# A change to a kernel

A Trainium2 kernel in Tile. Each change is traced through the code before it is run; then its result is given, and at the end why.

## The inputs

From the reference program:

~~~python
D_MODEL = 1024
BATCH = 1
SEQ = 512
DEPTH = 2
GRID_W = 64
CTX_LEN = 256
N_HEADS = 16
HEAD_DIM = D_MODEL // N_HEADS
NA_ROWS = 8
NA_COLS = 16
CONV_WIDTH = 3
FFN_HIDDEN = -(-8 * D_MODEL // (3 * 256)) * 256
EPS = 1e-6
NEG_INF = -1e30
kernel_name = "hybrid_conv_natten_prefix_dit"
_drawn_inputs = setup_inputs
def setup_inputs(seed: int = 0) -> dict:
    key = jax.random.key(seed)
    ks = jax.random.split(key, 18)
    D = D_MODEL
    n_conv = (DEPTH + 1) // 2
    n_attn = DEPTH // 2
    def nrm(k, shape):
        return jax.random.normal(k, shape, jnp.float32)
    def lin(k, shape, fan_in, gain=1.0):
        return nrm(k, shape) * (gain * fan_in ** -0.5)
    def norm_gain(k, shape):
        return 1.0 + 0.05 * nrm(k, shape)
    return {
        "x": nrm(ks[0], (BATCH, SEQ, D)),
        "c": nrm(ks[1], (BATCH, D)),
        "ctx": nrm(ks[2], (BATCH, CTX_LEN, D)),
        "c_ctx": nrm(ks[3], (D,)),
        "w_ada": lin(ks[4], (DEPTH, D, 6 * D), D, 0.5),
        "b_ada": 0.02 * nrm(ks[5], (DEPTH, 6 * D)),
        "norm_mix": norm_gain(ks[6], (DEPTH, D)),
        "norm_ffn": norm_gain(ks[7], (DEPTH, D)),
        "conv_w_in": lin(ks[8], (n_conv, D, 3 * D), D),
        "conv_w": lin(ks[9], (n_conv, CONV_WIDTH, D), CONV_WIDTH),
        "conv_w_out": lin(ks[10], (n_conv, D, D), D),
        "attn_w_qkv": lin(ks[11], (n_attn, D, 3 * D), D),
        "attn_q_norm": norm_gain(ks[12], (n_attn, HEAD_DIM)),
        "attn_k_norm": norm_gain(ks[13], (n_attn, HEAD_DIM)),
        "attn_rpb": 0.02 * nrm(ks[14], (n_attn, N_HEADS, 2 * NA_ROWS - 1, 2 * NA_COLS - 1)),
        "attn_w_out": lin(ks[15], (n_attn, D, D), D),
        "ffn_w_in": lin(ks[16], (DEPTH, D, 2 * FFN_HIDDEN), D),
        "ffn_w_out": lin(ks[17], (DEPTH, FFN_HIDDEN, D), FFN_HIDDEN),
    }
def setup_inputs(seed=0):
    import zlib
    import numpy as np
    out = dict(_drawn_inputs(seed))
    spreads = {}
    factors = {'ctx': 2.89, 'norm_ffn': 2.809, 'attn_q_norm': 8.0, 'attn_k_norm': 8.0, 'attn_rpb': 200.0}
    for name, (base, spread) in spreads.items():
        noise = np.random.default_rng([zlib.crc32(name.encode()), seed]).standard_normal(out[name].shape)
        drawn = base * np.exp(spread * noise) if base else spread * noise
        out[name] = __import__('jax').numpy.asarray(drawn.astype(out[name].dtype))
    for name, factor in factors.items():
        out[name] = (out[name] * factor).astype(out[name].dtype)
    return out
~~~

## The kernel

This version passes the check below. Parts that the changes do not touch are left out, as marked.

~~~python
from contextlib import ExitStack, nullcontext
import numpy as np
import concourse.bass as bass
import concourse.tile as tile
from concourse import mybir
from concourse._compat import with_exitstack
F32 = mybir.dt.float32
F32R = mybir.dt.float32r
AF = mybir.ActivationFunctionType
ALU = mybir.AluOpType
AX = mybir.AxisListType
P = 128
D = 1024
KT = D // P
NX = 512
NC = 256
NH = 16
HD = 64
HID = 2816
HT = HID // P
EPS = 1e-6
BIG = 1e30
V_BADA, V_NMIX, V_NFFN, V_CONV, V_C, V_CC, V_QN, V_KN = 0, 96, 112, 128, 152, 160, 168, 169
V_N = 170
C_ID, C_IND, C_SEL, C_MASK = 0, 128, 160, 288
MASK_AT = {0: (0, 192), 1: (192, 256), 2: (192, 256), 3: (448, 192)}
C_N = C_MASK + 640
# ... lines 28 to 38 left out
    attn_w_qkv: bass.AP,
    rpb: bass.AP,
    attn_w_out: bass.AP,
    ffn_w_in: bass.AP,
    ffn_w_out: bass.AP,
    outT: bass.AP,
):
    nc = tc.nc
    const = ctx.enter_context(tc.tile_pool(name="const", bufs=1))
    xr = ctx.enter_context(tc.tile_pool(name="xr", bufs=1))
    hx = ctx.enter_context(tc.tile_pool(name="hx", bufs=1))
    wp = ctx.enter_context(tc.tile_pool(name="wp", bufs=3))
    nrm = ctx.enter_context(tc.tile_pool(name="nrm", bufs=2))
    psum = ctx.enter_context(tc.tile_pool(name="psum", bufs=1, space=bass.MemoryType.PSUM))
    rings, turn = {}, {}
    def deal(**uses):
        rings.clear()
        rings.update(uses)
    def bank(use, name):
        ring = rings[use]
        turn[use] = turn.get(use, -1) + 1
        return psum.tile([P, 512], F32, name=name, tag=f"b{ring[turn[use] % len(ring)]}")
    vt = const.tile([P, V_N], F32, name="vt")
    nc.sync.dma_start(out=vt, in_=vec)
    ct = const.tile([P, C_N], F32, name="ct")
    nc.scalar.dma_start(out=ct[:, :C_MASK], in_=cst[:, :C_MASK])
    ident = ct[:, C_ID:C_ID + P]
    ind = ct[:, C_IND:C_IND + 32]
    sel = const.tile([P, P], F32R, name="sel")
    nc.vector.tensor_copy(out=sel, in_=ct[:, C_SEL:C_SEL + P])
    ones = const.tile([P, 32], F32, name="ones")
    nc.vector.memset(ones, 1.0)
    ones2 = const.tile([P, 2, 32], F32, name="ones2")
    nc.vector.memset(ones2, 0.0)
    nc.vector.memset(ones2[:, 0, 0:1], 1.0)
    nc.vector.memset(ones2[:, 1, 1:2], 1.0)
    eps = const.tile([P, 1], F32, name="eps")
    nc.vector.memset(eps, EPS)
    pick = const.tile([P, 4, P], F32, name="pick")
    nc.gpsimd.memset(pick, 0.0)
    for j in range(4):
        nc.gpsimd.memset(pick[32 * j:32 * j + 1, j, :], 1.0)
    cs = const.tile([P, KT, 32], F32, name="cs")
    nc.vector.memset(cs, 0.0)
    nc.scalar.activation(out=cs[:, :, 0], in_=vt[:, V_C:V_C + KT], func=AF.Silu)
    nc.scalar.activation(out=cs[:, :, 1], in_=vt[:, V_CC:V_CC + KT], func=AF.Silu)
    mod = [const.tile([P, 2, 48], F32, name=f"mod{i}") for i in range(2)]
    gains = {(0, 0): const.tile([P, 2, KT], F32, name="gain00")}
    x_t = [xr.tile([P, NX], F32, name=f"x{f}") for f in range(KT)]
    cc = [xr.tile([P, NX], F32, name=f"c{f}", tag=f"o{f}") for f in range(KT // 2)]
    c_t = [cc[f % 4][:, f // 4 * NC:(f // 4 + 1) * NC] for f in range(KT)]
    class Group:
        def __init__(self, key, tiles, cond, c0, n):
            self.key, self.cond, self.c0, self.n = key, cond, c0, n
            self.tiles = [t[:, c0:c0 + n] for t in tiles]
        def of(self, operand):
            return [[t[:, self.c0:self.c0 + self.n] for t in part] for part in operand]
    X, C = Group("x", x_t, 0, 0, NX), Group("c", c_t, 1, 0, NC)
    XA, XB = Group("x", x_t, 0, 0, NX // 2), Group("x", x_t, 0, NX // 2, NX // 2)
    FULL = {"x": X, "c": C}
    def in_order(inst):
        return tc.keep_in_program_order(inst)
    def load_set():
        return tc.keep_in_program_order(nc.scalar.add_instruction(mybir.InstLoadActFuncSet(
            name=nc.get_next_instruction_name(), engine=mybir.EngineType.Activation, act_func_set_id=6)))
    def behind(inst, prev):
        tc.add_manual_dep(inst, prev.name, mybir.DependencyInfo(
            mybir.DependencyClass.NoSync, mybir.DependencyReason.DATA), reason="order")
    def split(hi, lo, src, after=None, ordered=False):
        pinned = in_order if ordered else lambda m: m
        a = pinned(nc.scalar.copy(out=hi, in_=src))
        b = pinned(nc.vector.tensor_tensor(out=lo, in0=src, in1=hi.bitcast(F32), op=ALU.subtract))
        for m, prev in zip((a, b), after or ()):
            behind(m.ins, prev)
        return a.ins, b.ins
    hold = {}
    class Stream:
        def __init__(self, items, ahead=1):
            self.items, self.ahead, self.i, self.done, self.blocks = items, ahead, 0, [], {}
            self.hold = dict(hold)
            hold.clear()
        def _emit(self):
            key, half, src, nk, wide = self.items[len(self.done)]
            if key not in self.blocks:
                raw = wp.tile([P, 2048], F32, name="raw", tag="raw")
                raw_v = raw[:, :nk * wide].rearrange("p (k c) -> p k c", k=nk)
                nc.sync.dma_start(out=raw_v, in_=src)
                self.blocks = {k: v for k, v in self.blocks.items() if k[0] == key[0]}
                self.blocks[key] = raw_v
            s = self.blocks[key][:, :, half * P:(half + 1) * P]
            wh = wp.tile([P, 8 * P], F32R, name="wh", tag="wh")
            wl = wp.tile([P, 8 * P], F32R, name="wl", tag="wl")
            wh_v = wh[:, :nk * P].rearrange("p (k c) -> p k c", k=nk)
            wl_v = wl[:, :nk * P].rearrange("p (k c) -> p k c", k=nk)
            split(wh_v, wl_v, s, self.hold.get(len(self.done)))
            self.done.append([(wh_v[:, k, :], wl_v[:, k, :]) for k in range(nk)])
        def next(self):
            while len(self.done) < min(len(self.items), self.i + 1 + self.ahead):
                self._emit()
            w = self.done[self.i]
            self.done[self.i] = None
            self.i += 1
            return w
    def block(key, w, r0, nk, c0):
        src = w[r0:r0 + nk * P, c0:c0 + 256].rearrange("(k p) c -> p k c", p=P)
        return [(key, half, src, nk, 256) for half in range(2)]
    def single(key, w, r0, nk, c0):
        return [(key, 0, w[r0:r0 + nk * P, c0:c0 + P].rearrange("(k p) c -> p k c", p=P), nk, P)]
    def mm3_steps(outs, ws, hi, lo, step=0, first=True, last=True):
        nk = len(hi)
        for k in range(nk):
            for i, (part, src) in enumerate(((0, hi), (1, hi), (0, lo)) if len(outs) > 1 else ((0, hi), (0, lo), (1, hi))):
                for ps, w in zip(outs, ws):
                    m = nc.tensor.matmul(ps, w[k][part], src[k], start=(first and k == i == 0),
                                         stop=(last and k == nk - 1 and i == 2))
                    if mm3_steps.pin or mm3_steps.pin_all:
                        in_order(m)
                        mm3_steps.pin = False
                    if k == i == 0:
                        mm3_steps.begun.append(m.ins)
                    mm3_steps.last = m.ins
            if step and k % step == step - 1 and k < nk - 1:
                yield k
    mm3_steps.begun, mm3_steps.pin, mm3_steps.pin_all = [], False, False
    def mm3(outs, ws, hi, lo, hooks=None, first=True, last=True):
        mm3_steps.begun = []
        for k in mm3_steps(outs, ws, hi, lo, 1 if hooks else 0, first, last):
            if hooks and k in hooks:
                hooks[k]()
                mm3_steps.pin = True
    class Ada:
        def __init__(self, pool):
            self.pool = pool
            self.steps = [(i, q, half) for i in range(2) for q in range(4 if i == 0 else 0, 12) for half in range(2)]
            self.pos, self.todo = 0, None
        def first_load(self, k0, n, part):
            nk = 8 // n
            raw = wp.tile([P, 2048], F32, name="raw", tag="raw")
            raw = raw.rearrange("p (k w c) -> p k w c", k=nk, w=2)
            for w in range(2):
                c0 = w * D + k0 * P
                in_order(nc.sync.dma_start(
                    out=raw[:, :, w, :], in_=w_ada[0, part * nk * P:(part + 1) * nk * P, c0:c0 + n * P].rearrange(
                        "(k p) c -> p k c", p=P)))
            return raw
        def first_sum(self, n, part, raw):
            nk, wd = 8 // n, n // 2 * P
            if part == 0:
                self.ps = bank("ada", "ada_ps")
            for j in range(4):
                for k in range(part * nk, part * nk + nk):
                    kk = k - part * nk
                    in_order(nc.tensor.matmul(
                        self.ps[32 * j:32 * j + 32, :wd], cs[:, k, :], raw[:, kk, j // 2, j % 2 * wd:(j % 2 + 1) * wd],
                        start=(k == 0), stop=(k == KT - 1)))
        def first_finish(self, k0, n):
            wd = n // 2 * P
            row = nrm.tile([P, 512], F32, name="row", tag="row", bufs=1)
            nc.scalar.copy(out=row[:, :wd], in_=self.ps[:, :wd])
            tp = bank("ada", "ada_tp")
            for s in range(n // 2):
                in_order(nc.tensor.transpose(out=tp[:, s * P:(s + 1) * P], in_=row[:, s * P:(s + 1) * P],
                                             identity=ident))
            tv = tp[:, :wd].rearrange("p (s w j m) -> p w j s m", s=n // 2, w=2, j=2)
            def cols(v):
                return v.rearrange("p (w k) -> p w k", w=2)[:, :, k0:k0 + n].rearrange("p w (j s) -> p w j s", j=2)
# ... lines 205 to 210 left out
        def step(self, n=1):
            for _ in range(n):
                if self.pos < len(self.steps):
                    self._step(*self.steps[self.pos])
                    self.pos += 1
        def _step(self, i, q, half):
            raw = wp.tile([P, 2048], F32, name="raw", tag="raw")
# ... lines 218 to 221 left out
            if half == 0:
                self.flush()
                self.acc = [self.pool.tile([P, 512], F32, name=f"aa{c}", tag=f"aa{c}", bufs=1) for c in range(1 + both)]
            for kk in range(4):
                k = half * 4 + kk
                for c in range(1 + both):
# ... lines 228 to 237 left out
                    else:
                        pr = nrm.tile([P, 512], F32, name="pr", tag="t")
                        nc.scalar.activation(out=pr, in_=raw[:, kk, :], func=AF.Copy, scale=w)
                        nc.gpsimd.tensor_tensor(out=acc, in0=acc, in1=pr, op=ALU.add)
            if half == 0:
                return
            self.todo = (i, q, both, self.acc)
        def flush(self):
# ... lines 246 to 252 left out
            for c in range(1 + both):
                nc.tensor.matmul(self.ps[32 * j:32 * j + 32, :], ones2[:, c, :], accs[c],
                                 start=(c == 0), stop=(c == both))
            if j == 3:
                self.finish(i, q // 4)
        def finish(self, i, g):
            row = nrm.tile([P, 512], F32, name="row", tag="row", bufs=1)
            nc.vector.tensor_copy(out=row, in_=self.ps)
            tp = bank("ada", "ada_tp")
            for s in range(4):
                nc.tensor.transpose(out=tp[:, s * P:(s + 1) * P], in_=row[:, s * P:(s + 1) * P], identity=ident)
            tv = tp.rearrange("p (s j m) -> p j s m", s=4, j=4)
            ba = vt[:, V_BADA + i * 48 + g * 16:V_BADA + i * 48 + g * 16 + 16].rearrange("p (j s) -> p j s", j=4)
# ... lines 266 to 274 left out
            gt = const.tile([P, 2, KT], F32, name=f"gain{i}{which}")
# ... lines 276 to 280 left out
    def modv(i, cond, which, f):
        return mod[i][:, cond, which * 8 + f:which * 8 + f + 1]
    def newton(v, y):
        nc.vector.tensor_tensor(out=v, in0=v, in1=y, op=ALU.mult)
        nc.vector.scalar_tensor_tensor(out=v, in0=v, scalar=-0.5, in1=y, op0=ALU.mult, op1=ALU.mult)
        return nc.vector.scalar_tensor_tensor(out=y, in0=v, scalar=1.5, in1=y, op0=ALU.add, op1=ALU.mult)
    def rsqrt(v, y):
        nc.scalar.activation(out=y, in_=v, func=AF.Ln)
        nc.scalar.activation(out=y, in_=y, func=AF.Exp, scale=-0.5)
        newton(v, y)
    def operand(key):
        n = FULL[key].n
        return [[hx.tile([P, n], F32R, name=f"h{key}{part}{f}", tag=f"h{key}{part}{f}") for f in range(KT)]
                for part in "hl"]
    class Norm:
        def __init__(self, grp, i, which, slot, apart=1):
            self.grp, self.i, self.which, self.slot, self.apart, self.parts = grp, i, which, slot, apart, []
            self.a = nrm.tile([P, grp.n], F32, name=f"acc{slot}", tag=f"acc{slot}", bufs=1)
            self.bc, self.done = None, {}
        def square(self, f, eng):
            src, n = self.grp.tiles[f], self.grp.n
            if f == 0 and eng is nc.vector:
                eng.tensor_tensor(out=self.a, in0=src, in1=src, op=ALU.mult)
                return
            if f == 0:
                nc.scalar.activation(out=self.a, in_=src, func=AF.Square)
                return
            sq = nrm.tile([P, NX], F32, name="sq", tag="sq")[:, :n]
            if f == 1 and eng is nc.vector:
                eng.tensor_tensor(out=sq, in0=src, in1=src, op=ALU.mult)
            else:
                nc.scalar.activation(out=sq, in_=src, func=AF.Square)
            if f < KT - self.apart:
                eng.tensor_tensor(out=self.a, in0=self.a, in1=sq, op=ALU.add)
            else:
                self.parts.append(sq)
        def stats(self, use="mm", ordered=True, urgent=False):
            ch = self.grp.n // 4
            v = nrm.tile([P, P], F32, name="v", tag="v", bufs=1)[:, :ch]
            self.y = nrm.tile([P, P], F32, name="y", tag="y", bufs=1)[:, :ch]
            with tc.high_priority() if urgent else nullcontext():
                st = bank(use, "st")
                for p, part in enumerate([self.a] + self.parts):
                    for j in range(4):
                        m = nc.tensor.matmul(st[32 * j:32 * j + 32, 0:ch], ones, part[:, j * ch:(j + 1) * ch],
                                             start=(p == 0), stop=(p == self.apart))
                        if ordered:
                            tc.keep_in_program_order(m)
                nc.vector.tensor_scalar(out=v, in0=st[:, 0:ch], scalar1=1.0 / D, scalar2=EPS,
                                        op0=ALU.mult, op1=ALU.add)
                nc.scalar.activation(out=self.y, in_=st[:, 0:ch], func=AF.Ln, scale=1.0 / D, bias=eps)
                e = nc.scalar.activation(out=self.y, in_=self.y, func=AF.Exp, scale=-0.5)
                self.ready = (e.ins, newton(v, self.y).ins)
        def spread(self, use="mm", ordered=True):
            ch = self.grp.n // 4
            self.bc = bank(use, "bc")
            for j in range(4):
                m = nc.tensor.matmul(self.bc[:, j * ch:(j + 1) * ch], pick[:, j, :], self.y, start=True, stop=True)
                if ordered:
                    tc.keep_in_program_order(m)
        def apply(self, out, use="mm", ordered=True, urgent=False, tiles=range(KT)):
            grp, i, which = self.grp, self.i, self.which
            n, cond = grp.n, grp.cond
            his, los = grp.of(out)
            with tc.high_priority() if urgent else nullcontext():
                if self.bc is None:
                    self.spread(use, ordered)
                bc = self.bc
                for f in tiles:
                    t = nrm.tile([P, NX], F32, name="t", tag="t")[:, :n]
                    sh = modv(i, cond, 3 * which, f)
                    nc.vector.scalar_tensor_tensor(out=t, in0=grp.tiles[f], scalar=gains[(i, which)][:, cond, f:f + 1],
                                                   in1=bc[:, :n], op0=ALU.mult, op1=ALU.mult)
                    a = nc.scalar.activation(out=his[f], in_=t, func=AF.Identity, bias=sh)
                    b = nc.vector.scalar_tensor_tensor(out=los[f], in0=t, scalar=sh, in1=his[f].bitcast(F32),
                                                       op0=ALU.add, op1=ALU.subtract)
                    self.done[f] = (a.ins, b.ins)
    def residual_tile(i, gate, f, grp, w, src, norm, hooks=None):
        hi, lo = grp.of(src)
        ps = bank("mm", "ps")[:, :grp.n]
        mm3([ps], [w], hi, lo, hooks)
        residual_add(i, gate, f, grp, ps, norm)
    def residual_add(i, gate, f, grp, ps, norm):
        nc.vector.scalar_tensor_tensor(out=grp.tiles[f], in0=ps, scalar=modv(i, grp.cond, gate, f),
                                       in1=grp.tiles[f], op0=ALU.mult, op1=ALU.add)
        if norm is not None:
            norm.square(f, nc.gpsimd)
    def residual(stream, i, gate, groups, srcs, norms=None, out=None, use="ada"):
        tail = 2 if len(groups) == 2 and norms else 0
        ws = {}
        for f in range(KT):
            ws[f] = stream.next()
            for g, grp in enumerate(groups):
                if g == 0 or f < KT - tail:
                    residual_tile(i, gate, f, grp, ws[f], srcs[g], norms and norms[g])
        if not tail:
            return
        mm3_steps.pin_all = True
        for f, hooks in ((KT - 2, {5: lambda: norms[0].stats(use, urgent=True)}), (KT - 1, {3: lambda: norms[0].spread(use)})):
            residual_tile(i, gate, f, groups[1], ws[f], srcs[1], norms[1], hooks)
        mm3_steps.pin_all = False
        norms[0].apply(out, use, urgent=True)
        hold.update({1: norms[0].ready, 2: norms[0].done[3]})
    def swiglu(tmp, ap_, i, groups, hs, chunks, ada=None, begin=None, norms=None, out=None, end=None, begin_norm=None):
        w_in, w_out = ffn_w_in[i], ffn_w_out[i]
# ... lines 386 to 396 left out
        def gate(g, pg, pu, srcs):
            n = groups[g].n
            sg = tmp.tile([P, NX], F32, name="sg", tag="ta")[:, :n]
            nc.scalar.activation(out=sg, in_=pg[:, :n], func=AF.Silu)
            nc.vector.tensor_tensor(out=sg, in0=pu[:, :n], in1=sg, op=ALU.mult)
            ah = ap_.tile([P, n], F32R, name=f"ah{g}", tag=f"ah{g}")
            al = ap_.tile([P, n], F32R, name=f"al{g}", tag=f"al{g}")
            split(ah, al, sg)
            srcs[g][0].append(ah)
            srcs[g][1].append(al)
        for ci, n_t in enumerate(chunks):
            srcs = [([], []) for _ in groups]
            tt = 0
            if ci == 0 and begin is not None:
                ws = [st.next() for _ in range(2)]
                pss, prev = {}, {}
                def in_turn(g):
                    for m in mm3_steps.begun if g in prev else ():
                        behind(m, prev[g])
                    prev[g] = mm3_steps.last
                for g, sub, hooks, hooks3 in begin:
# ... lines 418 to 423 left out
                    for part in (((0, 1),) if hooks else ((0,), (1,))):
                        mm3([pss[g][p][:, c0:c1] for p in part], [ws[p] for p in part], *sub.of(hs[g]), hooks)
                    mm3_steps.pin_all = False
                    in_turn(g)
                    if c1 == groups[g].n:
# ... lines 429 to 465 left out
    with ExitStack() as l0:
        tmp = l0.enter_context(tc.tile_pool(name="tmp0", bufs=2))
        ap0 = l0.enter_context(tc.tile_pool(name="ap0", bufs=8))
# ... lines 469 to 473 left out
        for pr in range(1, KT // 2):
            c, u, b = [block((pr, part), w_in, 0, KT, part * D + pr * 256) for part in (1, 2, 0)]
            items += [c[0], u[0], b[0], c[1], u[1], b[1]]
        for pr in range(KT // 2):
# ... lines 478 to 482 left out
        def conv(g, grp, f, pc, pu, pb):
            n, pad = grp.n, 8 if g == 0 else 1
            cg = tmp.tile([P, NX], F32, name="cg", tag="ta")[:, :n]
            nc.scalar.copy(out=cg, in_=pc)
            z = tmp.tile([P, NX + 16], F32, name="z", tag="tb")[:, :n + 2 * pad]
            nc.vector.tensor_tensor(out=z[:, pad:pad + n], in0=pu, in1=cg, op=ALU.mult)
            nc.gpsimd.memset(z[:, 0:1], 0.0)
            nc.gpsimd.memset(z[:, n + 2 * pad - 1:n + 2 * pad], 0.0)
            if g == 0:
                nc.gpsimd.tensor_copy(out=z[:, 1:8], in_=z[:, pad + n - 8:pad + n - 1])
                nc.gpsimd.tensor_copy(out=z[:, pad + n:pad + n + 7], in_=z[:, pad + 1:pad + 8])
            wv = [vt[:, V_CONV + j * KT + f:V_CONV + j * KT + f + 1] for j in range(3)]
            a = tmp.tile([P, NX], F32, name="a", tag="ta")[:, :n]
# ... lines 496 to 500 left out
            ah = ap0.tile([P, n], F32R, name=f"ah{g}", tag=f"ah{g}")
            al = ap0.tile([P, n], F32R, name=f"al{g}", tag=f"al{g}")
# ... lines 503 to 505 left out
        def first_weights(q, j):
            part = (1, 2, 0)[j]
            if q < 2:
                raw = wp.tile([P, 8 * P], F32, name="fraw", tag="wh" if q == 0 else "wl")
            elif j == 2:
                raw = tmp.tile([P, 512], F32, name="fraw", tag=f"aa{q - 2}", bufs=1)
            elif q == 2:
                raw = tmp.tile([P, NX], F32, name="fraw", tag="ta")
            else:
                raw = tmp.tile([P, NX + 16], F32, name="fraw", tag="tb")
# ... lines 516 to 519 left out
            if q < 2:
                wh, wl = (ap0.tile([P, NX], F32R, name=nm, tag=nm) for nm in ("ah0", "al0"))
            else:
                if q == 2:
                    late[j] = [wp.tile([P, 8 * P], F32R, name=nm, tag=nm) for nm in ("wh", "wl")]
# ... lines 525 to 540 left out
        pss = [[bank("mm", "ps") for _ in range(2)] for _ in range(3)]
        mm3_steps.pin_all = True
        for q in range(4):
            k0 = 2 * q
# ... lines 545 to 560 left out
            else:
# ... lines 562 to 564 left out
                for f in range(KT):
                    nC.square(f, nc.gpsimd)
            def products(j, hooks=None):
                w = [half[k0:k0 + 2] for half in ws[j]]
                mm3(pss[j], w, *[part[k0:k0 + 2] for part in hs[0]], hooks, q == 0, q == 3)
            products(0, None if q < 3 else {0: lambda: nC.stats("aux", urgent=True)})
            if q < 3:
                ada.first_sum(2, 0, araw[0])
# ... lines 573 to 575 left out
            else:
                products(1)
                nC.spread("aux")
                products(2)
        mm3_steps.pin_all = False
        nC.apply(hs[1], urgent=True)
        for f in range(2):
            conv(0, X, f, *[pss[j][f] for j in range(3)])
# ... lines 584 to 593 left out
                w = st.next()
                for g, grp in enumerate(groups):
                    mm3([pss[g][j]], [w], *grp.of(hs[g]))
                if j == 0:
                    ada.flush()
            for g, grp in enumerate(groups):
                conv(g, grp, f, *pss[g])
            ada.step(4 if f == 5 else 2)
        ada.flush()
        norms, hs = [Norm(X, 0, 1, 0), Norm(C, 0, 1, 1)], [operand("x"), operand("c")]
        residual(st, 0, 2, groups, srcs, norms, hs[0])
        norms1, hs1 = [], [operand("x"), operand("c")]
        def end():
            ada.flush()
            load_set()
            norms1.extend([Norm(X, 1, 0, 0), Norm(C, 1, 0, 1)])
            return norms1, hs1[0]
        nC = norms[1]
        swiglu(tmp, ap0, 0, groups, hs, (6, 8, 8), ada,
               [(0, X, {3: nC.stats, 5: nC.spread}, None), (1, C, None, None)], end=end, begin_norm=nC)
    deal(mm=[0, 1, 2], s=[3, 4], tp=[5, 6], op=[7])
    NK = NC + NX + 64
    with ExitStack() as l1:
        pa = l1.enter_context(tc.tile_pool(name="pa", bufs=2))
        po = l1.enter_context(tc.tile_pool(name="po", bufs=1))
        g8 = vt[:, V_QN:V_QN + 1]
        nc.vector.tensor_scalar(out=g8, in0=vt[:, V_QN:V_QN + 1], scalar1=-(HD ** -0.5), scalar2=None, op0=ALU.mult)
        kn = vt[:, V_KN:V_KN + 1]
        sqc = nrm.tile([P, NX], F32, name="sqc", tag="acc0", bufs=1)
        nc.gpsimd.memset(sqc, 0.0)
        w = attn_w_qkv[0]
        items = []
        for pr in range(KT // 2):
            q, k, v = [block((pr, part), w, 0, KT, part * D + pr * 256) for part in range(3)]
            items += [q[0], k[0], v[0], q[1], k[1], v[1]]
        for pr in range(KT // 2):
            items += block((("o", pr), ""), attn_w_out[0], 0, KT - 2, pr * 256)
        st = Stream(items)
        def project(pr, r):
            wq, wk, wv = st.next(), st.next(), st.next() if pr else None
            q_sb = pa.tile([P, NX], F32, name="q_sb", tag="q_sb", bufs=1)
            k_sb = pa.tile([P, NC + NX], F32, name="k_sb", tag="k_sb", bufs=1)
            v_sb = pa.tile([P, NC + NX], F32, name="v_sb", tag="v_sb", bufs=1)
            r.update(q_sb=q_sb, k_sb=k_sb, v_sb=v_sb)
            bias = pa.tile([P, 2, 256], F32, name="bias", tag="bias", bufs=1)
            nc.scalar.dma_start(out=bias, in_=rpb[2 * pr:2 * pr + 2].rearrange("h q k -> q h k"))
            def take(ps, n, dst, gain, sq):
                if sq is None:
                    nc.scalar.copy(out=dst, in_=ps[:, :n])
                    return
                nc.scalar.activation(out=sq[:, :n], in_=ps[:, :n], func=AF.Square)
                nc.scalar.activation(out=dst, in_=ps[:, :n], func=AF.Copy, scale=gain)
            sq_q = nrm.tile([P, NX], F32, name="sq", tag="sq")
            sq_k = nrm.tile([P, NX], F32, name="sq", tag="sq")
            jobs = [(wq, NX, q_sb, g8, sq_q), (wk, NX, k_sb[:, NC:], kn, sq_k), (wv, NX, v_sb[:, NC:], None, None)]
            if pr == 0:
                pss = [bank("mm", "ps") for _ in range(3)]
                nC = norms1[1]
                mm3_steps.pin_all = True
                mm3(pss[:2], [wq, wk], *hs1[0], {4: lambda: nC.stats("tp")})
                mm3_steps.pin_all = False
                wv = st.next()
                mm3(pss[2:], [wv], *hs1[0], {1: lambda: nC.apply(hs1[1], "tp")})
                jobs[2] = (wv,) + jobs[2][1:]
                for ps, (_, n, dst, gain, sq) in zip(pss, jobs):
                    take(ps, n, dst, gain, sq)
                yield None
            else:
                for wt, n, dst, gain, sq in jobs:
                    ps = bank("mm", "ps")
                    yield from mm3_steps([ps], [wt], *hs1[0], 2)
                    take(ps, n, dst, gain, sq)
                    yield None
            for wt, n, dst, gain, sq in ((wk, NC, k_sb[:, :NC], kn, sqc), (wv, NC, v_sb[:, :NC], None, None)):
                ps = bank("mm", "ps")
                yield from mm3_steps([ps[:, :n]], [wt], *hs1[1], 4)
                take(ps, n, dst, gain, sq)
                yield None
            stt = bank("mm", "stt")
            for row, sq in ((0, sq_q), (32, sq_k), (64, sqc)):
                nc.tensor.matmul(stt[row:row + 32, :], ind, sq, start=True, stop=True)
            v = nrm.tile([P, 512], F32, name="rv", tag="row", bufs=1)[0:96]
            nc.vector.tensor_scalar(out=v, in0=stt[0:96, :], scalar1=1.0 / HD, scalar2=EPS, op0=ALU.mult, op1=ALU.add)
            r["v"] = v
            if pr < KT - 1:
                nb = pa.tile([P, 2, 640], F32, name="nb", tag="nb", bufs=1)
                at = {(a, b): nb[:, a, MASK_AT[b][0]:sum(MASK_AT[b])] for a in range(2) for b in (0, 1, 3)}
            else:
                nb = [hx.tile([P, NX], F32, name=f"nb{t}", tag=f"hx{t}") for t in ("h6", "l6", "h7")]
                at = {(a, b): nb[a][:, MASK_AT[b][0]:sum(MASK_AT[b])] for a in range(2) for b in (0, 1)}
                at.update({(a, 3): nb[2][:, a * 192:a * 192 + 192] for a in range(2)})
            for a in range(2):
                for b, lo in ((0, 64), (1, 0), (3, 0)):
                    m0, ln = MASK_AT[b]
                    nc.gpsimd.tensor_tensor(out=at[a, b], in0=ct[:, C_MASK + m0:C_MASK + m0 + ln],
                                            in1=bias[:, a, lo:lo + ln], op=ALU.subtract)
                at[a, 2] = at[a, 1]
            r["nb"] = at
        def operands(r):
            q_sb, k_sb, v_sb, v = r["q_sb"], r["k_sb"], r["v_sb"], r["v"]
            y = nrm.tile([P, 512], F32, name="ry", tag="t")[0:96]
            nc.scalar.activation(out=y, in_=v, func=AF.Ln)
            e = nc.scalar.activation(out=y, in_=y, func=AF.Exp, scale=-0.5)
            st.hold = {4: (e.ins, newton(v, y).ins)}
            yh = nrm.tile([P, 512], F32R, name="yh", tag="row", bufs=1)[0:96]
            yl = nrm.tile([P, 512], F32R, name="yl", tag="t")[0:96]
            st.hold[5] = split(yh, yl, y)
            vv = pa.tile([P, 6, P], F32, name="vv", tag="vv")
            t1 = bank("mm", "t1")
            vx = v_sb[:, NC:]
            edge = nrm.tile([P, P], F32, name="edge", tag="v", bufs=1)
            nc.gpsimd.tensor_copy(out=edge[:, 0:64], in_=vx[:, 0:64])
            nc.gpsimd.tensor_copy(out=edge[:, 64:128], in_=vx[:, NX - 64:NX])
            for s in range(3):
                nc.tensor.transpose(out=t1[:, s * P:(s + 1) * P], in_=vx[:, 64 + s * P:64 + (s + 1) * P], identity=ident)
            nc.tensor.transpose(out=t1[:, 3 * P:4 * P], in_=edge, identity=ident)
            nc.scalar.copy(out=vv[:, 0:4, :].rearrange("p a b -> p (a b)"), in_=t1)
            t2 = bank("mm", "t2")
            for s in range(2):
                nc.tensor.transpose(out=t2[:, s * P:(s + 1) * P], in_=v_sb[:, s * P:(s + 1) * P], identity=ident)
            nc.vector.tensor_copy(out=vv[:, 4:6, :].rearrange("p a b -> p (a b)"), in_=t2[:, 0:2 * P])
            yield
            for row, n, dst in ((0, NX, q_sb), (32, NX, k_sb[:, NC:]), (64, NC, k_sb[:, :NC])):
                bc = bank("mm", "bc")
                nc.tensor.matmul(bc[:, :n], sel[row:row + 32, :], yh[row:row + 32, :n], start=True, stop=False)
                nc.tensor.matmul(bc[:, :n], sel[row:row + 32, :], yl[row:row + 32, :n], start=False, stop=True)
                nc.vector.tensor_tensor(out=dst, in0=dst, in1=bc[:, :n], op=ALU.mult)
            yield
            qs = [pa.tile([P, NX], F32R, name=f"qs{a}", tag=f"qs{a}") for a in range(2)]
            kh = [pa.tile([P, NK], F32R, name=f"kh{a}", tag=f"kh{a}") for a in range(2)]
            kl = pa.tile([P, NK], F32R, name="kl", tag="kl")
            nk = NC + NX
            for a in range(2):
                own, oth = slice(64 * a, 64 * a + 64), slice(64 - 64 * a, 128 - 64 * a)
                nc.scalar.copy(out=qs[a][own], in_=q_sb[own])
                nc.vector.tensor_tensor(out=qs[a][oth], in0=q_sb[own], in1=qs[a][own].bitcast(F32), op=ALU.subtract)
                nc.scalar.copy(out=kh[a][own, :nk], in_=k_sb[own])
                nc.gpsimd.tensor_copy(out=kh[a][oth, :nk], in_=k_sb[own])
                nc.vector.tensor_tensor(out=kl[own, :nk], in0=k_sb[own], in1=kh[a][own, :nk].bitcast(F32), op=ALU.subtract)
                nc.gpsimd.memset(kh[a][:, nk:].bitcast(F32), 0.0)
            nc.gpsimd.memset(kl[:, nk:].bitcast(F32), 0.0)
            r["ops"] = (qs, kh, kl, vv, r["nb"])
        def keys(t, w0):
            return bass.AP(tensor=t.tensor, offset=t.offset, ap=[t.ap[0], [w0, 2], [1, 256]])
        def scores(r, b, a):
            qs, kh, kl, vv, nb = r["ops"]
            w0 = NC + max(0, P * b - 64)
            m0, ln = MASK_AT[b]
            tot = NC + ln
            own = slice(64 * a, 64 * a + 64)
            bs = slice(b * P, (b + 1) * P)
            s = bank("s", "s")
            nc.tensor.matmul(s, qs[a][:, bs], keys(kh[a], w0), start=True, stop=False)
            nc.tensor.matmul(s, qs[a][own, bs], keys(kl[own], w0), start=False, stop=True)
            mn = pa.tile([P, 4], F32, name="mn", tag="mn", bufs=4)
            nc.vector.tensor_reduce(out=mn[:, 0:1], in_=s[:, 0:NC], op=ALU.min, axis=AX.X)
            nc.vector.tensor_tensor_reduce(out=s[:, NC:tot], in0=s[:, NC:tot], in1=nb[a, b],
                                           scale=1.0, scalar=mn[:, 0:1], op0=ALU.add, op1=ALU.min,
                                           accum_out=mn[:, 1:2])
            pt = pa.tile([P, 512], F32, name="pt", tag="pt")
            nc.scalar.activation(out=pt[:, :tot], in_=s[:, :tot], func=AF.Exp, scale=-1.0, bias=mn[:, 1:2],
                                 accum_out=mn[:, 2:3])
            nc.vector.reciprocal(out=mn[:, 3:4], in_=mn[:, 2:3])
            nc.vector.tensor_scalar(out=pt[:, :tot], in0=pt[:, :tot], scalar1=mn[:, 3:4], scalar2=None, op0=ALU.mult)
            return pt
        def mean(r, b, a, pt, op_):
            vv = r["ops"][3]
            own = slice(64 * a, 64 * a + 64)
            tp = bank("tp", "tp")
            tps = pa.tile([P, 512], F32, name="tps", tag="tps")
            if b == 0:
                tl = [(0, 0, P, 4), (P, 0, P, 5), (NC + 64, 0, P, 0), (NC, 0, 64, 3)]
            elif b == 3:
                tl = [(0, 0, P, 4), (P, 0, P, 5), (NC, 0, P, 2), (NC + 64, 64, P, 3)]
            else:
                tl = [(0, 0, P, 4), (P, 0, P, 5), (NC, 0, P, b - 1), (NC + P, 0, P, b)]
            for j, (c0, p0, p1, vi) in enumerate(tl):
                nc.tensor.transpose(out=tp[0:p1, j * P:(j + 1) * P], in_=pt[:, c0:c0 + p1], identity=ident)
            if b == 0:
                nc.scalar.copy(out=tps[:, 0:3 * P], in_=tp[:, 0:3 * P])
                nc.scalar.copy(out=tps[0:64, 3 * P:4 * P], in_=tp[0:64, 3 * P:4 * P])
            else:
                nc.scalar.copy(out=tps, in_=tp)
            for j, (c0, p0, p1, vi) in enumerate(tl):
                nc.tensor.matmul(op_[own, 0:P], vv[p0:p1, vi, own], tps[p0:p1, j * P:(j + 1) * P],
                                 start=(j == 0), stop=(j == 3))
        def drain(gen):
            for _ in gen:
                pass
        o_t, osrc = [], [[], []]
        def split_o(f, c0=0, c1=NX):
            if c0 == 0:
                for p, lst in enumerate(osrc):
                    if f < KT - 2:
                        lst.append(hx.tile([P, NX], F32R, name=f"hx{'hl'[p]}{f}", tag=f"hx{'hl'[p]}{f}"))
                    else:
                        tag, n = (("q_sb", NX), ("k_sb", NC + NX), ("v_sb", NC + NX), ("bias", NX))[2 * (f - KT + 2) + p]
                        lst.append(pa.tile([P, n], F32R, name=f"os{p}{f}", tag=tag, bufs=1)[:, :NX])
            split(osrc[0][f][:, c0:c1], osrc[1][f][:, c0:c1], o_t[f][:, c0:c1])
        last, norms = [], []
        def load_last():
            raw = wp.tile([P, 2048], F32, name="raw", tag="raw").rearrange("p (k c) -> p k c", k=2)
            nc.sync.dma_start(out=raw, in_=attn_w_out[0, (KT - 2) * P:KT * P, :].rearrange("(k p) c -> p k c", p=P))
            for k in range(2):
                for c in range(4):
                    hi, lo = (hx.tile([P, NC], F32R, name=f"hc{part}{4 * k + c}", tag=f"hc{part}{4 * k + c}")
                              for part in "hl")
                    split(hi, lo, raw[:, k, c * 256:(c + 1) * 256], ordered=True)
                    last.append((hi, lo))
                    yield
        def out_last(g, grp):
            for f in range(KT):
                w = [[t[:, f % 2 * P:(f % 2 + 1) * P] for t in last[4 * k + f // 2]] for k in range(2)]
                residual_tile(1, 2, f, grp, w, [part[KT - 2:] for part in osrc], norms[g])
                yield
        def out_first():
            for f in range(KT):
                ps = bank("mm", "ps")
                yield from mm3_steps([ps], [st.next()], osrc[0][:KT - 2], osrc[1][:KT - 2], 2)
                residual_add(1, 2, f, X, ps, None)
                yield None
        r, nxt = {}, {}
        drain(project(0, r))
        o_t += [(xr if f < 4 else po).tile([P, NX], F32, name=f"o{f}", tag=f"o{f}") for f in range(KT)]
# ... lines 818 to 841 left out
        for pr in range(KT - 2):
            pairs[pr + 2] = {}
            ops, prj = operands(pairs[pr + 1]), project(pr + 2, pairs[pr + 2])
            run([(pr, b, a) for b in range(4) for a in range(2)], [ops, prj, ops, prj, prj, ops] + [prj] * 17,
                lambda u: 2 * (u + 1) + u // 2)
            del pairs[pr]
# ... lines 848 to 851 left out
        def after_a():
            yield from out_last(0, XA)
            norms[0].stats()
            yield
            norms[0].spread()
            held.append(rings["mm"][turn["mm"] % 3])
            yield
            hs.append(operand("x"))
            for f in range(KT):
                norms[0].apply(hs[0], tiles=[f])
                yield
        ops, outs, ld, nxt = operands(pairs[KT - 1]), out_first(), load_last(), after_a()
        run([(pr, 2 * h + b, a) for h in range(2) for pr in (KT - 2, KT - 1) for b in range(2) for a in range(2)],
            [ops, outs, ops, outs, outs, ops] + [outs] * 5 + [ld, outs, outs] * 8 + [nxt] * 19, lambda u: 5 * (u + 1) // 2 + u // 2)
        deal(mm=[b for b in range(8) if b not in held])
        drain(out_last(1, XB))
    with ExitStack() as l2:
        tmp = l2.enter_context(tc.tile_pool(name="tmp2", bufs=3))
        ap2 = l2.enter_context(tc.tile_pool(name="ap2", bufs=10))
# ... lines 871 to 890 left out
def _feat(a):
    return a.reshape(-1, P).T
def kernel(x, c, ctx, c_ctx, w_ada, b_ada, norm_mix, norm_ffn, conv_w_in, conv_w, conv_w_out,
# ... lines 894 to 899 left out
    vec = np.concatenate([
        _feat(f(b_ada)), _feat(f(norm_mix)), _feat(f(norm_ffn)), _feat(f(conv_w)), _feat(f(c)), _feat(f(c_ctx)),
        np.tile(f(attn_q_norm)[0], 2)[:, None], np.tile(f(attn_k_norm)[0], 2)[:, None]], axis=1)
# ... lines 903 to 906 left out
    ins = dict(xT=xT, ctxT=f(ctx)[0].T, vec=vec, cst=_const_table(), w_ada=f(w_ada), conv_w_in=f(conv_w_in),
               conv_w_out=f(conv_w_out), attn_w_qkv=f(attn_w_qkv), rpb=rp, attn_w_out=f(attn_w_out),
               ffn_w_in=f(ffn_w_in), ffn_w_out=f(ffn_w_out))
    nc = _bacc.Bacc("TRN2", target_bir_lowering=False, num_devices=1)
    arrays, args = {}, []
    for name, a in ins.items():
        a = np.ascontiguousarray(a)
        arrays[f"in_{name}_dram"] = a
        args.append(nc.dram_tensor(f"in_{name}_dram", a.shape, mybir.dt.from_np(a.dtype), kind="ExternalInput").ap())
    args.append(nc.dram_tensor("out_0_dram", (D, NX), F32, kind="ExternalOutput").ap())
    with _tile.TileContext(nc, schedule_with_timeline_sim=True) as tc:
        dit_kernel(tc, *args)
    r = _run(nc, [arrays], core_ids=[0])
# ... lines 920 to 922 left out
~~~

## The check

Each version is built for the chip and then run in the instruction-level simulator with its race detector on. The run must end, and the outputs must be finite and agree with the reference within bounds. A version can fail by a data race, a semaphore race, a deadlock, NaN or inf, wrong values, a read of memory that it has not written, or a refusal by the build. The simulator fills memory that was never written with NaN and refuses most reads of bytes that still belong to an earlier tile. Tile gives a tile its slot at its first write; tiles of one tag take their slots in the order in which the code first writes them, while other ready work may be reordered; a deadlock over slots is found when the kernel is built.

## Change 1, to the kernel above

~~~diff
--- before.py
+++ after.py
@@ -74,10 +74,10 @@
     nc.vector.memset(ones2[:, 1, 1:2], 1.0)
     eps = const.tile([P, 1], F32, name="eps")
     nc.vector.memset(eps, EPS)
-    pick = const.tile([P, 4, P], F32, name="pick")
+    pick = const.tile([P, P], F32, name="pick")
     nc.gpsimd.memset(pick, 0.0)
     for j in range(4):
-        nc.gpsimd.memset(pick[32 * j:32 * j + 1, j, :], 1.0)
+        nc.gpsimd.memset(pick[32 * j:32 * j + 1, :], 1.0)
     cs = const.tile([P, KT, 32], F32, name="cs")
     nc.vector.memset(cs, 0.0)
     nc.scalar.activation(out=cs[:, :, 0], in_=vt[:, V_C:V_C + KT], func=AF.Silu)
@@ -335,7 +335,8 @@
             ch = self.grp.n // 4
             self.bc = bank(use, "bc")
             for j in range(4):
-                m = nc.tensor.matmul(self.bc[:, j * ch:(j + 1) * ch], pick[:, j, :], self.y, start=True, stop=True)
+                rows = slice(32 * j, 32 * j + 32)
+                m = nc.tensor.matmul(self.bc[:, j * ch:(j + 1) * ch], pick[rows, :], self.y[rows, :], start=True, stop=True)
                 if ordered:
                     tc.keep_in_program_order(m)
         def apply(self, out, use="mm", ordered=True, urgent=False, tiles=range(KT)):
@@ -629,12 +630,16 @@
         for pr in range(KT // 2):
             items += block((("o", pr), ""), attn_w_out[0], 0, KT - 2, pr * 256)
         st = Stream(items)
+        qls = [[pa.tile([P, NX], F32R, name=f"ql{t}{a}", tag=f"ql{t}{a}", bufs=1) for a in range(2)] for t in range(2)]
+        for t in range(2):
+            for a in range(2):
+                nc.gpsimd.memset(qls[t][a][64 - 64 * a:128 - 64 * a, :].bitcast(F32), 0.0)
         def project(pr, r):
             wq, wk, wv = st.next(), st.next(), st.next() if pr else None
             q_sb = pa.tile([P, NX], F32, name="q_sb", tag="q_sb", bufs=1)
             k_sb = pa.tile([P, NC + NX], F32, name="k_sb", tag="k_sb", bufs=1)
             v_sb = pa.tile([P, NC + NX], F32, name="v_sb", tag="v_sb", bufs=1)
-            r.update(q_sb=q_sb, k_sb=k_sb, v_sb=v_sb)
+            r.update(q_sb=q_sb, k_sb=k_sb, v_sb=v_sb, pr=pr)
             bias = pa.tile([P, 2, 256], F32, name="bias", tag="bias", bufs=1)
             nc.scalar.dma_start(out=bias, in_=rpb[2 * pr:2 * pr + 2].rearrange("h q k -> q h k"))
             def take(ps, n, dst, gain, sq):
@@ -719,32 +724,30 @@
                 nc.tensor.matmul(bc[:, :n], sel[row:row + 32, :], yl[row:row + 32, :n], start=False, stop=True)
                 nc.vector.tensor_tensor(out=dst, in0=dst, in1=bc[:, :n], op=ALU.mult)
             yield
-            qs = [pa.tile([P, NX], F32R, name=f"qs{a}", tag=f"qs{a}") for a in range(2)]
-            kh = [pa.tile([P, NK], F32R, name=f"kh{a}", tag=f"kh{a}") for a in range(2)]
-            kl = pa.tile([P, NK], F32R, name="kl", tag="kl")
+            qh = [pa.tile([P, NX], F32R, name=f"qh{a}", tag=f"qh{a}") for a in range(2)]
+            ks = [pa.tile([P, NK], F32R, name=f"ks{a}", tag=f"ks{a}") for a in range(2)]
+            ql = qls[r["pr"] % 2]
             nk = NC + NX
             for a in range(2):
                 own, oth = slice(64 * a, 64 * a + 64), slice(64 - 64 * a, 128 - 64 * a)
-                nc.scalar.copy(out=qs[a][own], in_=q_sb[own])
-                nc.vector.tensor_tensor(out=qs[a][oth], in0=q_sb[own], in1=qs[a][own].bitcast(F32), op=ALU.subtract)
-                nc.scalar.copy(out=kh[a][own, :nk], in_=k_sb[own])
-                nc.gpsimd.tensor_copy(out=kh[a][oth, :nk], in_=k_sb[own])
-                nc.vector.tensor_tensor(out=kl[own, :nk], in0=k_sb[own], in1=kh[a][own, :nk].bitcast(F32), op=ALU.subtract)
-                nc.gpsimd.memset(kh[a][:, nk:].bitcast(F32), 0.0)
-            nc.gpsimd.memset(kl[:, nk:].bitcast(F32), 0.0)
-            r["ops"] = (qs, kh, kl, vv, r["nb"])
+                nc.scalar.copy(out=qh[a][own], in_=q_sb[own])
+                nc.gpsimd.tensor_copy(out=qh[a][oth], in_=q_sb[own])
+                nc.vector.tensor_tensor(out=ql[a][own], in0=q_sb[own], in1=qh[a][own].bitcast(F32), op=ALU.subtract)
+                nc.scalar.copy(out=ks[a][own, :nk], in_=k_sb[own])
+                nc.vector.tensor_tensor(out=ks[a][oth, :nk], in0=k_sb[own], in1=ks[a][own, :nk].bitcast(F32), op=ALU.subtract)
+                nc.gpsimd.memset(ks[a][:, nk:].bitcast(F32), 0.0)
+            r["ops"] = (qh, ql, ks, vv, r["nb"])
         def keys(t, w0):
             return bass.AP(tensor=t.tensor, offset=t.offset, ap=[t.ap[0], [w0, 2], [1, 256]])
         def scores(r, b, a):
-            qs, kh, kl, vv, nb = r["ops"]
+            qh, ql, ks, vv, nb = r["ops"]
             w0 = NC + max(0, P * b - 64)
             m0, ln = MASK_AT[b]
             tot = NC + ln
-            own = slice(64 * a, 64 * a + 64)
             bs = slice(b * P, (b + 1) * P)
             s = bank("s", "s")
-            nc.tensor.matmul(s, qs[a][:, bs], keys(kh[a], w0), start=True, stop=False)
-            nc.tensor.matmul(s, qs[a][own, bs], keys(kl[own], w0), start=False, stop=True)
+            nc.tensor.matmul(s, qh[a][:, bs], keys(ks[a], w0), start=True, stop=False)
+            nc.tensor.matmul(s, ql[a][:, bs], keys(ks[a], w0), start=False, stop=True)
             mn = pa.tile([P, 4], F32, name="mn", tag="mn", bufs=4)
             nc.vector.tensor_reduce(out=mn[:, 0:1], in_=s[:, 0:NC], op=ALU.min, axis=AX.X)
             nc.vector.tensor_tensor_reduce(out=s[:, NC:tot], in0=s[:, NC:tot], in1=nb[a, b],
~~~

### Trace

1. The hunks in order.
- H1: `pick` goes from [P, 4, P] to [P, P] fp32. Rows 0, 32, 64 and 96 are set to 1.0 on GpSimd. Pool `const`.
- H2: `Norm.spread` issues four matmuls with K=32, operands on partitions 32j..32j+31, each writing `self.bc[:, j*ch:(j+1)*ch]` of one PSUM tile.
- H3: four persistent tiles `ql00, ql01, ql10, ql11` [P, 512] F32R in `pa`, bufs=1. The other 64-partition half of each is zeroed on GpSimd.
- H4: `r` gains `pr`.
- H5: tags `qs{a}`, `kh{a}`, `kl` are replaced by `qh{a}` [P,512] and `ks{a}` [P,832]. `ql = qls[pr % 2]`.
- H6: both score matmuls become K=128 on `keys(ks[a], w0)` into bank use "s".

2. H1, contents and order. `memset(pick, 0.0)` covers all 128 partitions, then `memset(pick[32*j:32*j+1, :], 1.0)` writes one partition at starts 0, 32, 64, 96. These are write-after-write on one tile and Tile tracks them. Every byte is written before `spread` reads it. The size falls from 2048 to 512 bytes per partition.

3. H2, arithmetic. In `stats`, `st[32*j:32*j+32, 0:ch]` receives `ones.T @ part[:, j*ch:(j+1)*ch]`, so every row of quadrant j holds the sums of chunk j, and `self.y` [128, ch] is written on all partitions. The old product was sum over k of pick[k,j,m]·y[k,n] = y[32j,n]. The new product is sum over k in 32j..32j+31 of pick[k,m]·y[k,n] = y[32j,n]. The values agree. With `start=True, stop=True` on each, every matmul clears the bank's written-bits but overwrites only its own columns, and nothing accumulates afterwards, so the data of earlier j stay.

4. H2, tile positions. Do the four matmuls sit in different row tiles? The Trainium skill, "TensorE: Matmul & The Clock Gate", states that the row position follows the start partition of `lhsT` and `rhs`, that 0/32/64/96 are the allowed positions, and that K=32 matmuls in distinct row groups run concurrently, starting a few ns apart. Loop by hand for group X (n=512, ch=128):
- j=0: rows 0..31, row tile 0, output partitions 0..127, columns 0..127 (bytes 0..511).
- j=1: rows 32..63, row tile 32, columns 128..255 (bytes 512..1023).
- j=2: rows 64..95, row tile 64, columns 256..383.
- j=3: rows 96..127, row tile 96, columns 384..511 (bytes 1536..2047).
For C, XA, XB (n=256, ch=64) the columns are 0..63, ..., 192..255. In all cases `self.bc = bank(use, "bc")` is a single [P, 512] fp32 tile, 2048 bytes, one bank, and M=128 makes each matmul write all four quadrants of it. Before the change all four were K=128 in the full array, row tile 0.

5. H2, ordering between them. What separates j=0 from j=1? The outputs are disjoint columns, so there is no data dependency by address. The lines offer only `tc.keep_in_program_order(m)`, which fixes issue order on the TensorE queue and adds no wait for completion. Tile serializes same-bank pairs of two different engines, but gives two TensorE instructions queue order only, which does not cover different row tiles. The Trainium skill, "PSUM — Partial Sum Buffer", states that different row tiles may not access one bank at the same time, that software has to synchronize them, and that two such writes into one bank and quadrant raise the collision error from four fp32 columns per matmul upward; here there are 64 or 128. In-order start and end of matmuls does not remove the overlap in between. All four have their inputs ready together, since `self.y` is finished by `newton` before j=0. Finding: four unordered writes from four row tiles into one bank, a PSUM bank conflict.

6. Is the same pattern already in the passing code? In `operands`, `for row, n, dst in ((0,...),(32,...),(64,...))` uses `sel[row:row+32, :]`, but `bc = bank("mm", "bc")` stands inside the loop, so each row tile has its own bank, and the two matmuls of one trip share a row tile. `stats` and `stt` vary the output quadrant, with K=128. The old `scores` pair and the K=64 matmul in `mean` write the same bytes as a full-array matmul, sharing array rows with it. None is a case of disjoint row groups in one bank.

7. When it is first met. The printed lines call `nC.spread("aux")` at q=3 of layer 0, and `apply` calls `spread` when `self.bc is None`. The first normalisation of X lies in left-out lines and may call it earlier. Either way it precedes all attention code.

8. H3 and H5, writers. `ql[a][oth]` is zeroed once: a=0 gives partitions 64..127, a=1 gives 0..63, matching `oth`. `ql[a][own]` is written per pair by `tensor_tensor(out=ql[a][own], in0=q_sb[own], ...)`. `qh[a]` is written on `own` by ScalarE and on `oth` by GpSimd. `ks[a][:, :768]` is written in both halves, and `ks[a][:, 768:832]` by the memset. `keys` for b=3 has w0 = 256+320 = 576, reading up to 831, inside NK=832. Both SBUF inputs of each VectorE subtract start on `own`. All operands are SBUF, legal for GpSimd.

9. H5 and H6, values. First matmul: own rows give qh·kh, where `ks[own]` is the rounded key; other rows give `qh[oth]`·kl. `qh[oth]` is a GpSimd copy into F32R and multiplies only the small kl term. Second matmul: ql·kh on own rows plus 0·kl. kl is finite, so no NaN arises. The three terms match the old qh·kh + ql·kh + qh·kl.

10. Reuse of `qls`. Does `operands(pr+1)` overwrite what `scores` of an earlier pair still reads? In the loop pr=0..5, `operands(pairs[pr+1])` writes parity (pr+1)%2 while the units of pr read parity pr%2. The previous readers of that parity, pair pr-1, were traced in the earlier `run`, so Tile orders the write after them. In the last `run`, `operands(pairs[7])` writes parity 1 while pair 6 reads parity 0. `run` is partly left out; its pacing is not changed by the diff.

11. SBUF, bytes per partition. Removed: qs 2×2×2048 = 8192, kh 2×2×3328 = 13312, kl 2×3328 = 6656, total 28160. Added: qh 8192, ks 13312, ql 4×2048 = 8192, total 29696. Growth 1536 in `pa`, offset by 1536 saved in `pick`. Net zero. The four `ql` tags have one tile each, so no slot cycle forms.

12. Weighing. The attention rewrite closes on writers, values, reuse and space. The fault is step 5: K=32 matmuls from row tiles 0, 32, 64, 96 write one bank with queue order only, on every call of `spread`, early in layer 0. A refusal at build time of that pattern or of start partition 96 is possible, but the printed lines do not show it. The forecast is failure by PSUM bank conflict, reported as a data race.

Verdict before the run: it fails with a data race (chance of passing: 17 in 100).

### Result

The version failed with a data race.

~~~text
PsumBankConflict: PSUM bank conflict (core 0): PE WRITE(bc_238) and the earlier PE WRITE(bc_238) both use PSUM bank 0, partitions 0-31, and nothing orders them: the earlier instruction is PE instruction #41 and engine PE is only synchronized with PE instructions through #8. PSUM collision: two Tensor Engine matmuls from different row tiles (stationary operands at SBUF partitions 0 and 32, tiling mode 32x128) write the same PSUM bank quadrant (partitions 0-127 and 0-127) without ordering. The PE array runs different row tiles of one tiling mode concurrently; on trn2 this is NRT error 1004 (PSUM_COLLISION) at 4 or more fp32 columns per matmul and silently wrong sums at 1-2 columns.
Prior Instruction I-239 :  PE Matmult wait:S[Pool_49]>=2 out=[dt.float32@bc_238_set:[[512, 128], [1, 128]]] in=[dt.float32@y_189_set:[[128, 32], [1, 128]], dt.float32@pick_87_set:[[128, 32], [1, 128]]] start_tensor_calc=True stop_tensor_calc=True tile_size=(32, 128) tile_position=(0, 0)  update:S[PE_49]++1
Current Instruction I-240 :  PE Matmult wait:S[Pool_49]>=3 out=[dt.float32@bc_238_set+128:[[512, 128], [1, 128]]] in=[dt.float32@y_189_set+4096:[[128, 32], [1, 128]], dt.float32@pick_87_set+4096:[[128, 32], [1, 128]]] start_tensor_calc=True stop_tensor_calc=True tile_size=(32, 128) tile_position=(32, 0)  update:S[PE_49]++1
~~~

## Trying a fix

Step 5 found it: I-239 and I-240 write `bc_238` from tile positions (0, 0) and (32, 0), bank 0, unordered. A repair needs one row tile for all writers. Splitting outputs into 32-partition quadrants allows K=128 while `pick` keeps 512 bytes.

~~~diff
--- before.py
+++ after.py
@@ -75,8 +75,8 @@
     eps = const.tile([P, 1], F32, name="eps")
     nc.vector.memset(eps, EPS)
-    pick = const.tile([P, P], F32, name="pick")
+    pick = const.tile([P, 4, 32], F32, name="pick")
     nc.gpsimd.memset(pick, 0.0)
     for j in range(4):
-        nc.gpsimd.memset(pick[32 * j:32 * j + 1, :], 1.0)
+        nc.gpsimd.memset(pick[32 * j:32 * j + 1, j, :], 1.0)
     cs = const.tile([P, KT, 32], F32, name="cs")
     nc.vector.memset(cs, 0.0)
@@ -336,8 +336,9 @@
             self.bc = bank(use, "bc")
             for j in range(4):
-                rows = slice(32 * j, 32 * j + 32)
-                m = nc.tensor.matmul(self.bc[:, j * ch:(j + 1) * ch], pick[rows, :], self.y[rows, :], start=True, stop=True)
-                if ordered:
-                    tc.keep_in_program_order(m)
+                for q in range(4):
+                    m = nc.tensor.matmul(self.bc[32 * q:32 * q + 32, j * ch:(j + 1) * ch], pick[:, j, :], self.y,
+                                         start=True, stop=True)
+                    if ordered:
+                        tc.keep_in_program_order(m)
         def apply(self, out, use="mm", ordered=True, urgent=False, tiles=range(KT)):
             grp, i, which = self.grp, self.i, self.which
~~~

Every spread matmul now has K=128 from partition 0, so only column tiles differ, the form `stats` already uses. Sixteen writes cover four quadrants by four chunks, each value y[32j,n], and never accumulate. `pick` still takes 512 bytes, leaving the space balance at zero. The risks are the changed schedule from twelve additional matmuls per spread and a fault in the attention rewrite, which the first run never reached. Chance of passing: 85 in 100.

The patched version passed the check.

The run confirms that the patched version builds, ends and agrees with the reference; it was not run on a chip. The patch cures the fault and keeps the 512-byte `pick`, but gives up the K=32 row groups. "A repair needs one row tile for all writers" is too strict: separate PSUM tiles for the row tiles, or a wait for completion between the writes, would also do. The attention hunks passed along with it, but no run tested them alone.

## Why change 1 failed

The Trainium skill, "PSUM — Partial Sum Buffer", decides the case: different row tiles must not access one bank at the same time, and software must order them. It reports the collision as measured on trn2, so the fault is not only the simulator's. Before the change, `pick[:, j, :]` and the whole `self.y` kept all four matmuls on one shared bank in the full array, with no separate row tiles.

The trace in hindsight. Steps 4 and 5 decided it. The sums of step 11 recount: 28160 removed, 29696 added, 1536 saved in `pick`. The result settles the doubt in step 12: the build accepted the pattern, start partition 96 included. It also narrows step 7: 128 columns mean ch=128, group X, while the printed `nC.spread("aux")` has ch=64 if that `nC` is the context's norm, so the first call came likely from left-out lines. Step 10 rested on the partly left-out `run`; the patched version keeps the attention rewrite unchanged and passes, which supports steps 8 to 11 in the simulator only.

To carry over. When a change cuts a matmul's operands to partition slices starting at 0, 32, 64 or 96, list the PSUM bank and quadrants each slice writes: different row tiles of one tiling mode writing one bank quadrant need separate PSUM tiles, a form that keeps all writers in one row tile, or a wait for completion or an explicit drain between the writes, since disjoint columns and program order do not separate them.
